# A change to a kernel

A Trainium2 kernel in raw Bass. Each change is traced through the code before it is run; then its result is given, and at the end why.

## The inputs

From the reference program:

~~~python
D_MODEL = 2048
BATCH = 1
SEQ = 512
DEPTH = 1
DEC_BATCH = 8
DEC_SEQ = 16
PAST_LEN = 256
CHUNK = 64
D_MIX = D_MODEL
D_A = D_MIX // 2
D_B = D_MIX - D_A
A_HEADS = 4
A_DV = D_A // A_HEADS
A_DQK = A_DV // 2
QK_W = 2 * A_HEADS * A_DQK
CONV_W = 4
B_GROUP = 16
B_GROUPS = D_B // B_GROUP
B_STATE = 64
D_FF = -(-8 * D_MODEL // (3 * 256)) * 256
N_IN = QK_W + 2 * D_A + 2 * A_HEADS + D_B
EPS = 1e-6
kernel_name = 'hymba_mlstm_s5_stream_step'
~~~

The reference program's inputs, by name, type and shape:

~~~text
x_prompt: float32 [1, 512, 2048]
x_sample: float32 [8, 16, 2048]
state_conv: float32 [1, 8, 3, 1024]
state_mlstm_c: float32 [1, 8, 4, 256, 128]
state_mlstm_n: float32 [1, 8, 4, 128]
state_mlstm_m: float32 [1, 8, 4]
state_s5_re: float32 [1, 8, 64, 64]
state_s5_im: float32 [1, 8, 64, 64]
g_pre_mix: float32 [1, 2048]
w_in: float32 [1, 2048, 4104]
w_conv: float32 [1, 4, 1024]
b_conv: float32 [1, 1024]
b_igate: float32 [1, 4]
b_fgate: float32 [1, 4]
g_mh: float32 [1, 1024]
s5_lam_re: float32 [1, 64, 64]
s5_lam_im: float32 [1, 64, 64]
s5_log_dt: float32 [1, 64]
s5_b_re: float32 [1, 64, 64, 16]
s5_b_im: float32 [1, 64, 64, 16]
s5_c_re: float32 [1, 64, 16, 64]
s5_c_im: float32 [1, 64, 16, 64]
s5_d: float32 [1, 1024]
w_glu: float32 [1, 1024, 1024]
b_glu: float32 [1, 1024]
w_out: float32 [1, 2048, 2048]
g_post_mix: float32 [1, 2048]
g_pre_ffn: float32 [1, 2048]
w_gate: float32 [1, 2048, 5632]
w_up: float32 [1, 2048, 5632]
w_down: float32 [1, 5632, 2048]
g_post_ffn: float32 [1, 2048]
~~~

## The kernel

This version passes the check below. Parts that the changes do not touch are left out, as marked.

~~~python
from contextlib import ExitStack
import numpy as np
import concourse.bass as bass
from concourse import mybir
from concourse.alu_op_type import AluOpType as ALU
F32 = mybir.dt.float32
F32R = mybir.dt.float32r
ACT = mybir.ActivationFunctionType
AX = mybir.AxisListType
P = 128
D = 2048
KT = D // P
SEQ, NB, DSEQ = 512, 8, 16
TT = (SEQ + NB * DSEQ) // P
T = TT * P
HALF = T // 2
SAMPLE = SEQ // P
H, DV, DQK = 4, 256, 128
VA1 = DV + 1
QK = 2 * H * DQK
DA = H * DV
DB = D - DA
CONV = 4
HIST = CONV - 1
G, GI, NS = 64, 16, 64
PAIRS = G // 2
FR = P // GI
STEPS = T // FR
PSTEPS = SEQ // FR
BP = 4
BLOCKS = PAIRS // BP
DFF = 5632
FB = 512
NFB = DFF // FB
EPS = 1e-6
UNIT = 2048
U_S5, U_QK, U_V, U_OG = 0, 8, 16, 24
U_GLU, U_OUT, U_FFN = 32, 36, 52
N_UNITS = U_FFN + 12 * NFB
COL_V, COL_OG, COL_GATE, COL_U = QK, QK + DA, QK + 2 * DA, QK + 2 * DA + 2 * H
MASKED = -1.0e30
ROUND = 12582912.0
TWO_PI = 2.0 * np.pi
# ... lines 44 to 46 left out
KB = 1024
GP = 12
GW = GP * (KT - 1) + P
R_CONV, R_BCONV, R_BGLU, R_GMH, R_S5D, R_HIST = 0, 4, 5, 6, 7, 8
NROWS = R_HIST + NB * HIST
def build(nc, a, o):
    base = nc.sbuf_base + (-nc.sbuf_base) % 32
    CONST, RING, R1, R2 = 0, 7 * KB, 55 * KB, 135 * KB
    def at(name, shape, offset, dtype=F32):
        return nc.alloc_sbuf_tensor_at(name, shape, dtype, offset=base + offset)
    place = [CONST]
    def const(name, shape, dtype=F32):
        t = at(name, shape, place[0], dtype)
        place[0] += -(-int(np.prod(shape[1:])) * 4 // 32) * 32
        assert place[0] <= 7 * KB, place[0]
        return t
# ... lines 63 to 66 left out
    conv_tail = const("conv_tail", [P, 8, 27])
    diag16 = const("diag16", [P, GI])
    n0 = const("n0", [P, NB, H])
    n_new = const("n_new", [P, NB, H])
    exp_neg_m = const("exp_neg_m", [P, TT, H])
    stat = const("stat", [P, 8, 20])
    bgate = const("bgate", [36, 1])
    m0s = const("m0s", [4, NB])
    decay = const("decay", [P, H, NB])
    vec = const("vec", [P, NROWS])
    raw = [at(f"raw{s}", [P, UNIT], RING + 8 * KB * s) for s in range(2)]
    w_hi = [at(f"w_hi{s}", [P, UNIT], RING + 16 * KB + 8 * KB * s, F32R) for s in range(2)]
    w_lo = [at(f"w_lo{s}", [P, UNIT], RING + 32 * KB + 8 * KB * s, F32R) for s in range(2)]
# ... lines 80 to 113 left out
    Q = R1 + 42 * KB + 256
# ... lines 115 to 126 left out
    s5_io = at("s5_io", [P, 2, 2, P], RING + 46 * KB)
# ... lines 128 to 155 left out
    mix = at("mix", [P, TT, D], R2)
    g_post = at("g_post", [P, D], R2 + 40 * KB)
    g_ffn = at("g_ffn", [P, D], R2 + 48 * KB)
    xres = [at(f"xres{s}", [P, D], place) for s, place in
            enumerate((R2 + 56 * KB, R2 + 64 * KB, RING + 32 * KB, RING + 40 * KB))]
# ... lines 161 to 169 left out
    def dram(name, shape):
        return nc.dram_tensor(name, shape, F32, kind="Internal").ap()
# ... lines 172 to 179 left out
    with ExitStack() as ctx:
        psum = ctx.enter_context(nc.psum_tensor("psum", [P, 8, 512], F32))
        def sem(name):
            return ctx.enter_context(nc.semaphore(name))
        raw_loaded = [sem(f"raw_loaded{s}") for s in range(2)]
        hi_ready, lo_ready = sem("hi_ready"), sem("lo_ready")
        pe_done = sem("pe_done")
# ... lines 187 to 189 left out
        ssq_ready, mean_ready, root_ready = sem("ssq_ready"), sem("mean_ready"), sem("root_ready")
# ... lines 191 to 200 left out
        tok_evac = sem("tok_evac")
# ... lines 202 to 207 left out
        u_loaded, s5_in = [sem(f"u_loaded{s}") for s in range(2)], sem("s5_in")
# ... lines 209 to 239 left out
        ha_stored, hrow_loaded = ([sem(f"ha_stored{s}") for s in range(2)],
                                  [sem(f"hrow_loaded{s}") for s in range(2)])
        oat_done, oat_hi, oat_lo = sem("oat_done"), sem("oat_hi"), sem("oat_lo")
        gate_ready, ob_first, ob_ready, ob_hi, ob_lo = (
            sem("gate_ready"), sem("ob_first"), sem("ob_ready"), sem("ob_hi"), sem("ob_lo"))
        gp_loaded, xr_loaded = sem("gp_loaded"), [sem(f"xr_loaded{s}") for s in range(4)]
        mix_normed, xr_ready, xr_stored = (
            sem("mix_normed"), sem("xr_ready"), [sem(f"xr_stored{s}") for s in range(4)])
        acc_zero, sg_ready, hid_ready, h_hi_ready, h_lo_ready = (
            sem("acc_zero"), sem("sg_ready"), sem("hid_ready"), sem("h_hi_ready"), sem("h_lo_ready"))
        last_loaded, ff_normed = sem("last_loaded"), sem("ff_normed")
        y_by_pool, y_by_dve = sem("y_by_pool"), sem("y_by_dve")
        res_stored = sem("res_stored")
        def step_slices(tile):
            if tile < SAMPLE:
                return a["x_prompt"][0, P * tile:P * (tile + 1), :]
            return a["x_sample"].rearrange("b t d -> (b t) d")
        w_in, w_glu, w_out = a["w_in"][0], a["w_glu"][0], a["w_out"][0]
        w_gate, w_up, w_down = a["w_gate"][0], a["w_up"][0], a["w_down"][0]
        def cols_of(w, col, width=P):
            return w[:, bass.ds(col, width)].rearrange("(k p) n -> p k n", p=P)
        def rows_of(w, row, col):
            return w[bass.ds(row, 4 * P), bass.ds(col, 512)].rearrange("(k p) n -> p k n", p=P)
        def as_unit(t, k):
            return t[:].rearrange("p (k n) -> p k n", k=k)
        def streams(t):
            return t[:, HIST + SEQ:].rearrange("p (b s) -> p b s", b=NB)
        def powers(eng, after, dst, tmp, first, matrix, pairs, sign):
            n = pairs.stop - pairs.start
            shape = [P, n, FR, GI]
            lr, li = (lbp[:, r, pairs, first:first + FR].unsqueeze(3).to_broadcast(shape) for r in range(2))
            xr, xi = (matrix[:, r, pairs, :].unsqueeze(2).to_broadcast(shape) for r in range(2))
            re, im = (dst[:, r, :, :].rearrange("p q (k i) -> p q k i", k=FR) for r in range(2))
            t = tmp[:].rearrange("p q (k i) -> p q k i", k=FR)
            add, sub = (ALU.add, ALU.subtract) if sign > 0 else (ALU.subtract, ALU.add)
            eng.tensor_tensor(re, lr, xr, ALU.mult)
            after(eng.tensor_tensor(t, li, xi, ALU.mult))
            after(eng.tensor_tensor(re, re, t, add))
            eng.tensor_tensor(im, lr, xi, ALU.mult)
            after(eng.tensor_tensor(t, li, xr, ALU.mult))
            return eng.tensor_tensor(im, im, t, sub)
        def input_powers(eng, after, k):
            return powers(eng, after, bpw[k % 2], btmp[k % 2], 0, bbar, slice(BP * k, BP * (k + 1)), -1)
        PIPE = [(stage, k - lag) for k in range(TT + 2) for stage, lag in (("sums", 0), ("split", 1))
                if 0 <= k - lag < TT]
        PIPE2 = [(stage, k - lag) for k in range(TT + 2)
                 for stage, lag in (("mix", 0), ("hidden", 1), ("split", 2)) if 0 <= k - lag < TT]
        s5_c = {0: a["s5_c_re"], 1: a["s5_c_im"]}
        s5_b = {0: a["s5_b_re"], 1: a["s5_b_im"]}
        s5_state = {0: a["state_s5_re"], 1: a["state_s5_im"]}
        ON_POOL, ON_DVE = (0, 2), (1, 3, 4)
        N_SMALL = 18
        block = ctx.enter_context(nc.Block())
        OUT_SMALL = 9
        def store_y(sp, t):
            dst = (o["y_prompt"][0, P * t:P * (t + 1), :] if t < SAMPLE else
                   o["y_sample"].rearrange("b t d -> (b t) d"))
            if t in ON_POOL:
                sp.wait_ge(y_by_pool, ON_POOL.index(t) + 1)
            else:
                sp.wait_ge(y_by_dve, ON_DVE.index(t) + 1)
            sp.dma_start(dst, xlast[t][:]).then_inc(res_stored, 16)
        @block.sync
        def _(sp):
            def load(n, s, src, k):
                sp.wait_ge(lo_ready, n - 1)
                sp.dma_start(as_unit(raw[s], k), src).then_inc(raw_loaded[s], 16)
            for t in (1, 3):
                sp.dma_start(xrow[t][:], step_slices(t)).then_inc(x_loaded[t], 16)
            for s in range(2):
                sp.dma_start(as_unit(raw[s], KT), cols_of(w_in, COL_U + P * s)).then_inc(raw_loaded[s], 16)
            with sp.Fori(1, 4) as i:
                for j in range(2):
# ... lines 313 to 322 left out
                for j in range(4):
                    load(4 * i + (U_V + j), j % 2, rows_of(w_in, 4 * P * j, 512 * i + COL_V), 4)
            def load_cpw(k):
                sp.dma_start(cpw[k % 2][:], cpw_dram[k]).then_inc(cpw_loaded[k % 2], 16)
            sp.wait_ge(cpw_stored, 16 * 2 * BLOCKS)
            sp.wait_ge(pe_done, 5 * U_GLU)
            load_cpw(0)
            for h in range(2):
                for r in range(FR):
                    sp.dma_start(u_in[GI * (7 - r):GI * (8 - r), G // 2 * h:G // 2 * (h + 1), :],
                                 u_dram[DB // 2 * h:DB // 2 * (h + 1), STEPS * r:STEPS * (r + 1)]
                                 .rearrange("(g i) c -> i g c", i=GI)).then_inc(u_loaded[h], 16)
            load_cpw(1)
            for r in range(2):
                sp.dma_start(s5_io[:, r, :, :],
                             s5_state[r][0].rearrange("b (a g) p -> (b a) (g p)", g=2)
                             .rearrange("(q x) p -> x q p", q=2)).then_inc(s5_in, 16)
            for k in range(BLOCKS):
                if k + 2 < BLOCKS:
                    sp.wait_ge(k_done, k + 1)
                    load_cpw(k + 2)
                sp.wait_ge(k_ready, 2 * k + 2)
                sp.dma_start(k_dram[k], kpad[k % 2][:]).then_inc(k_stored[k % 2], 16)
            def head_state(x, h, v):
                return x[0, :, h].rearrange("b (v p) d -> v p b d", v=2)[v]
            def load_c0(h):
                for v in range(2):
                    sp.dma_start(c0n[h % 2][:, v, :, :], head_state(a["state_mlstm_c"], h, v)
                                 ).then_inc(c0_loaded[h % 2], 16)
            def load_toep(k):
                sp.wait_ge(k_stored[k % 2], 16 * (k // 2 + 1))
                for r in range(FR):
                    sp.dma_start(toep[k % 4][GI * r:GI * (r + 1), :, :],
                                 k_dram[k].rearrange("(g j) c -> j g c", j=GI)[:, :, GI * r:GI * r + P]
                                 ).then_inc(toep_loaded[k % 4], 16)
            def load_og(t):
                sp.dma_start(og_in[t % 2][:].rearrange("p h v -> p (h v)"), og_dram[P * t:P * (t + 1), :]
                             ).then_inc(og_loaded[t % 2], 16)
# ... lines 361 to 388 left out
            def load_hrow(t):
                sp.dma_start(hrow[t % 2][:], ha_dram[P * t:P * (t + 1), :]).then_inc(hrow_loaded[t % 2], 16)
            def load_z(k):
                sp.wait_ge(y_stored[k % 2], 16 * FR * (k // 2 + 1))
                if k >= 2:
                    sp.wait_ge(z_loaded[k % 2], 16 * (k // 2))
                sp.dma_start(z[:, k, :], y_dram[P * k:P * (k + 1), :]).then_inc(z_loaded[k % 2], 16)
# ... lines 396 to 419 left out
            for t in range(4):
                if t + 2 < TT and t < 2:
                    sp.wait_ge(oat_done, 2 * t + 2)
                    load_hrow(t + 2)
                if t == 1:
                    sp.wait_ge(oat_done, 6)
                    load_hrow(4)
                if t < 2:
                    load(U_GLU + 2 + t, t % 2, cols_of(w_glu, 256 * (t + 2), 256), 8)
                else:
                    load(U_OUT + t - 2, t % 2, rows_of(w_out, 4 * P * (t - 2), 0), 4)
            for j in range(2, 4):
                load(U_OUT + j, j % 2, rows_of(w_out, 4 * P * j, 0), 4)
            with sp.Fori(1, 4) as i:
                for j in range(4):
                    load(4 * i + (U_OUT + j), j % 2, rows_of(w_out, 4 * P * j, 512 * i), 4)
            for s in range(2):
                sp.dma_start((g_post, g_ffn)[s][:], a[("g_post_mix", "g_pre_ffn")[s]].broadcast_to((P, D))
                             ).then_inc(gp_loaded, 16)
            for t in range(TT):
                if t == 2:
                    load(U_FFN, 0, cols_of(w_gate, 0), KT)
                    load(U_FFN + 1, 1, cols_of(w_up, 0), KT)
                if t == 2:
                    sp.wait_ge(pe_done, 5 * U_FFN)
                if t < 4:
                    sp.dma_start(xres[t][:], step_slices(t)).then_inc(xr_loaded[t], 16)
            for t in range(TT):
                sp.wait_ge(xr_ready, t + 1)
                sp.dma_start(x_dram[P * t:P * (t + 1), :], xres[t % 4][:]).then_inc(xr_stored[t % 4], 16)
                if t == 0:
                    sp.wait_ge(normed, TT + 1)
                    sp.wait_ge(xr_stored[0], 16)
                    sp.dma_start(xres[0][:], step_slices(4)).then_inc(xr_loaded[0], 16)
            for j in range(2, 8):
                load(U_FFN + j, j % 2, cols_of((w_gate, w_up)[j % 2], P * (j // 2)), KT)
            for j in range(4):
                load(U_FFN + 8 + j, j % 2, rows_of(w_down, 0, 512 * j), 4)
            with sp.Fori(1, NFB) as i:
# ... lines 459 to 461 left out
                for j in range(4):
                    load(12 * i + (U_FFN + 8 + j), j % 2, rows_of(w_down, FB * i, 512 * j), 4)
            sp.wait_ge(pe_done, 5 * (N_UNITS - 4))
            sp.dma_start(g_last[:], a["g_post_ffn"].broadcast_to((P, D))).then_inc(gp_loaded, 16)
            for s in range(4):
                sp.wait_ge(xr_stored[s], 32 if s == 0 else 16)
# ... lines 468 to 473 left out
        def _(pe):
            PARTS = ((0, 0), (0, 1), (1, 0))
            def transpose_rows(src, first):
                for q in range(4):
                    n = first + q
                    if n >= 4:
                        pe.wait_ge(tr_lo, n - 3)
                    for k in range(4):
                        m = pe.transpose(psum[:, q, P * k:P * (k + 1)],
                                         src[:, P * (4 * q + k):P * (4 * q + k + 1)], ident[:])
                    m.then_inc(tr_done, 1)
            def channel_unit(slot, bank, rows, kts=KT, part=0, rows_ready=None):
                w = (w_hi[slot], w_lo[slot])
                width = UNIT // kts
# ... lines 488 to 498 left out
                return m
            def row_unit(slot, rows, k0, first, last):
                w = (w_hi[slot], w_lo[slot])
                for t in range(TT):
                    for k in range(4):
                        for wp, rp in PARTS:
                            m = pe.matmul(psum[:, t, :], rows[rp][:, k0 + k, P * t:P * (t + 1)],
                                          w[wp][:, 512 * k:512 * (k + 1)],
                                          start=(first and k == 0 and wp == 0 and rp == 0),
                                          stop=(last and k == 3 and wp == 1))
                    m.then_inc(pe_done, 1)
            xt = (xt_hi, xt_lo)
            pe.wait_ge(const_ready, 3)
# ... lines 512 to 528 left out
            for j in range(2):
                pe.wait_ge(lo_ready, j + 1)
                channel_unit(j, 2 * j, xt).then_inc(pe_done, 5)
            with pe.Fori(1, 4) as i:
                for j in range(2):
                    pe.wait_ge(lo_ready, 2 * i + (j + 1))
                    pe.wait_ge(bank_free, 2 * i + (j - 1))
                    channel_unit(j, 2 * j, xt).then_inc(pe_done, 5)
            pe.wait_ge(gate_w_ready, 2)
            pe.wait_ge(small_ev, 2)
# ... lines 539 to 551 left out
            with pe.Fori(0, 4) as i:
                for j in range(2):
                    pe.wait_ge(lo_ready, 2 * i + (U_QK + j + 1))
                    pe.wait_ge(bank_free, 2 * i + (U_QK + j - 1))
                    channel_unit(j, 2 * j, xt).then_inc(pe_done, 5)
            pe.wait_ge(bank_free, 16)
            for j in range(4):
                pe.wait_ge(lo_ready, U_V + j + 1)
                row_unit(j % 2, xt, 4 * j, j == 0, j == 3)
            with pe.Fori(1, 4) as i:
                pe.wait_ge(tok_evac, 5 * i)
                for j in range(4):
                    pe.wait_ge(lo_ready, 4 * i + (U_V + j + 1))
# ... lines 565 to 569 left out
            m.then_inc(tail_done, 1)
            pe.wait_ge(s5_in, 32)
            for r in range(2):
                for q in range(2):
# ... lines 574 to 576 left out
            pe.wait_ge(tail_ev, 1)
            pe.wait_ge(tok_evac, 20)
            pe.wait_ge(s5_state_in, 2)
            def transpose_input(k):
                pe.wait_ge(bpw_ready[k % 2], k // 2 + 1)
                if k:
                    pe.wait_ge(bwt_ready, k)
                for r in range(2):
                    for q in range(BP):
                        m = pe.transpose(psum[:, 6 + r, P * q:P * (q + 1)], bpw[k % 2][:, r, q, :], ident[:])
                m.then_inc(bwt_done, 1)
# ... lines 588 to 736 left out
            def mlstm_to_channels(t):
                pe.wait_ge(hrow_loaded[t % 2], 16 * (t // 2 + 1))
                for q in range(2):
                    n = 2 * t + q
                    if n >= 4:
                        pe.wait_ge(oat_lo, n - 3)
                    for k in range(4):
                        m = pe.transpose(psum[:, 4 + n % 4, P * k:P * (k + 1)],
                                         hrow[t % 2][:, P * (4 * q + k):P * (4 * q + k + 1)], ident[:])
                    m.then_inc(oat_done, 1)
# ... lines 747 to 777 left out
            BANKS = [q % 8 if q < 16 else q - 12 for q in range(20)]
# ... lines 779 to 813 left out
        def _(act):
            chained = [0]
            def after(ins):
                chained[0] += 1
                ins.then_inc(act_chain, 1)
                act.wait_ge(act_chain, chained[0])
            def split(half, s):
                act.wait_ge(raw_loaded[s], 16 * half + 16)
                act.wait_ge(pe_done, 10 * half + (5 * s - 5))
                act.activation(w_hi[s][:], raw[s][:], ACT.Copy).then_inc(hi_ready, 1)
# ... lines 824 to 827 left out
            def small(dst, src):
                n_small[0] += 1
                act.dma_start(dst, src).then_inc(small_loaded, 16)
# ... lines 831 to 847 left out
            def rms_sums(n, src, scratch):
                act.activation(scratch, src, ACT.Square, accum_out=stat[:, 0, n:n + 1]).then_inc(ssq_ready, 1)
                act.wait_ge(mean_ready, n + 1)
                act.activation(stat[:, 2, n:n + 1], stat[:, 1, n:n + 1], ACT.Sqrt).then_inc(root_ready, 1)
            def tile_hi(dst, t, first):
                for q in range(4):
                    act.wait_ge(tr_done, first + q + 1)
                    act.activation(dst[:, 4 * q:4 * q + 4, P * t:P * (t + 1)],
                                   psum[:, q, :].rearrange("p (k n) -> p k n", k=4),
                                   ACT.Copy).then_inc(tr_hi, 1)
            for stage, t in PIPE:
# ... lines 859 to 863 left out
                if t == 0:
                    act.dma_start(xrow[0][:], step_slices(4)).then_inc(x_loaded[0], 16)
                if t in (2, 3):
                    act.wait_ge(raw_loaded[t - 2], 16)
# ... lines 868 to 885 left out
            with act.Fori(0, 4) as i:
                for j in range(2):
                    act.wait_ge(pe_done, 10 * i + (5 * j + 5))
                    act.wait_ge(u_stored[j], 16 * i + 16)
                    act.activation(u_out[j][:, :, 0:40],
# ... lines 891 to 912 left out
            with act.Fori(0, 4) as i:
                for j in range(2):
                    act.wait_ge(pe_done, 10 * i + (5 * (U_QK + j) + 5))
                    act.wait_ge(conv_read, 2 * i + (j + 1))
                    buf = conv_in[j]
# ... lines 918 to 929 left out
            with act.Fori(0, 2) as i:
                for j in range(4):
                    if j == 3:
                        for t in range(TT):
                            act.wait_ge(pe_done, 20 * i + (5 * (U_V + 3) + t + 1))
                            act.activation(va[:, t, bass.ds(2 * i, 2), 0:DV],
                                           psum[:, t, :].rearrange("p (h v) -> p h v", h=2),
                                           ACT.Copy).then_inc(tok_evac, 1)
                    split(2 * i + (U_V // 2 + 1 + j // 2), j % 2)
            for c in range(2):
                for j in range(4):
                    if j == 3:
                        for t in range(TT):
                            n = TT * c + t
                            act.wait_ge(pe_done, 5 * (U_OG + 4 * c + 3) + t + 1)
                            if n >= 2:
                                act.wait_ge(og_stored[n % 2], 16 * (n // 2))
                            act.activation(og_out[n % 2][:], psum[:, t, :], ACT.Sigmoid).then_inc(tok_evac, 1)
                            act.wait_ge(tok_evac, 10 + n + 1)
                            act.dma_start(og_dram[P * t:P * (t + 1), 512 * c:512 * (c + 1)],
                                          og_out[n % 2][:]).then_inc(og_stored[n % 2], 16)
# ... lines 951 to 991 left out
            def head_sums(t):
                act.wait_ge(num_evac, H * (t + 1))
                for h in range(H):
                    m = act.activation(sq_out[:], hraw[t % 2][:, h, 0:DV], ACT.Square,
                                       accum_out=stat[:, 4, 4 * t + h:4 * t + h + 1])
                    if h < H - 1:
                        after(m)
                m.then_inc(oa_sums, 1)
                act.wait_ge(oa_mean, t + 1)
                act.activation(stat[:, 6, 4 * t:4 * t + 4], stat[:, 5, 4 * t:4 * t + 4],
                               ACT.Sqrt).then_inc(oa_root, 1)
            def store_ha(t):
                act.wait_ge(oa_ready, t + 1)
                act.dma_start(ha_dram[P * t:P * (t + 1), :], og_in[t % 2][:].rearrange("p h v -> p (h v)")
                              ).then_inc(ha_stored[t % 2], 16)
# ... lines 1007 to 1052 left out
            for r in range(2):
                act.dma_start(o[("s5re_p", "s5im_p")[r]][0, 0].rearrange("(a g) p -> a (g p)", g=2),
                              s5p_out[:, r, :]).then_inc(out_stored, 16)
                act.dma_start(o[("s5re_s", "s5im_s")[r]][0].rearrange("b (a g) p -> (b a) (g p)", g=2)
                              .rearrange("(q x) p -> x q p", q=2), s5_io[:, r, :, :]).then_inc(out_stored, 16)
            def z_part(c):
                if 0 <= c < BLOCKS:
                    act.wait_ge(z_loaded[c % 2], 16 * (c // 2 + 1))
                    act.activation(z[:, c, :], z[:, c, :], ACT.Gelu_apprx_tanh).then_inc(z_ready, 1)
                if c >= 1:
                    act.wait_ge(z_ready, c)
                    act.activation(z_hi[:, c - 1, :], z[:, c - 1, :], ACT.Copy).then_inc(z_hi_ready, 1)
# ... lines 1065 to 1078 left out
            def mlstm_tile(t):
                for q in range(2):
                    n = 2 * t + q
                    act.wait_ge(oat_done, n + 1)
                    for k in range(4):
                        m = act.activation(ot_hi[:, 4 * q + k, P * t:P * (t + 1)],
                                           psum[:, 4 + n % 4, P * k:P * (k + 1)], ACT.Copy,
                                           scale=chan[:, 4 * q + k, R_GMH:R_GMH + 1])
                    m.then_inc(oat_hi, 1)
            mlstm_tile(0)
            mlstm_tile(1)
            for j in range(4):
                for c in range(2):
                    n = 2 * j + c
                    act.wait_ge(pe_done, 5 * (U_GLU + j) + 2 + 3 * c)
                    act.activation(psum[:, 2 * c:2 * c + 2, 0:HALF], psum[:, 2 * c:2 * c + 2, 0:HALF],
                                   ACT.Sigmoid, bias=chan[:, n, R_BGLU:R_BGLU + 1]).then_inc(gate_ready, 1)
                    act.wait_ge(ob_ready, n + 1)
                    act.activation(ot_hi[:, 8 + n, :], ob[:], ACT.Copy).then_inc(ob_hi, 1)
                split((U_GLU + 2 + j) // 2, j % 2)
                if j + 2 < TT:
                    mlstm_tile(j + 2)
            def out_chunk(i, last=False):
                for j in range(4):
                    if j == 3:
                        for t in range(TT):
                            act.wait_ge(pe_done, 20 * i + (5 * (U_OUT + 3) + t + 1))
                            act.activation(mix[:, t, bass.ds(512 * i, 512)], psum[:, t, :],
                                           ACT.Copy).then_inc(tok_evac, 1)
                    if not (last and j >= 2):
                        split(2 * i + (U_OUT // 2 + 1 + j // 2), j % 2)
            with act.Fori(0, 3) as i:
                out_chunk(i)
            out_chunk(3, last=True)
            act.wait_ge(tok_evac, 40)
            n = TT
            for stage, t in PIPE2:
                if stage == "mix":
                    rms_sums(n, mix[:, t, :], psum[:, 4:8, :])
                elif stage == "hidden":
                    act.wait_ge(xr_ready, t + 1)
                    rms_sums(n, xres[t % 4][:], psum[:, 4:8, :])
                else:
                    tile_hi(ht_hi, t, 4 * TT + 4 * t)
                    if t >= 3:
                        split(U_FFN // 2, t - 3)
                n += stage != "split"
            for s in range(2):
                act.wait_ge(xr_stored[s], 16 * (2 - s))
            def ffn_block(i, last=False):
                for j in range(12):
                    p = j // 2
                    bank = 4 * (p % 2)
                    if j < 8 and j % 2 == 0:
                        act.wait_ge(pe_done, 60 * i + (5 * (U_FFN + j) + 5))
                        if p:
                            act.wait_ge(hid_ready, 8 * i + 2 * p)
                        for h in range(2):
                            act.activation(sg[:, h, :], psum[:, bank + h, 0:HALF], ACT.Silu).then_inc(sg_ready, 1)
                    elif j < 8:
                        for h in range(2):
                            act.wait_ge(hid_ready, 8 * i + (2 * p + h + 1))
                            if p == 0 and h == 0:
                                act.wait_ge(pe_done, 60 * i + 5 * U_FFN)
                            act.activation(h_hi[:, p, HALF * h:HALF * (h + 1)], hid[:, h, :],
                                           ACT.Copy).then_inc(h_hi_ready, 1)
                    if not (last and j >= 10):
                        split(6 * i + ((U_FFN + 2 + j) // 2), j % 2)
# ... lines 1147 to 1149 left out
            for t in range(TT):
                act.wait_ge(tok_evac, 40 + 20 * NFB - TT + t + 1)
                rms_sums(3 * TT + t, acc[:, t, :], psum[:, 0:4, :])
        @block.vector
        def _(dve):
            chained = [0]
            def after(ins):
                chained[0] += 1
                ins.then_inc(dve_chain, 1)
                dve.wait_ge(dve_chain, chained[0])
            def split(n, s):
                dve.wait_ge(hi_ready, n + 1)
                dve.tensor_tensor(w_lo[s][:], raw[s][:], w_hi[s][:].bitcast(F32),
                                  ALU.subtract).then_inc(lo_ready, 1)
            def rms_factor(n):
                dve.wait_ge(ssq_ready, n + 1)
                dve.tensor_scalar(stat[:, 1, n:n + 1], stat[:, 0, n:n + 1], 1.0 / D, EPS, ALU.mult,
                                  ALU.add).then_inc(mean_ready, 1)
                dve.wait_ge(root_ready, n + 1)
                after(dve.reciprocal(stat[:, 3, n:n + 1], stat[:, 2, n:n + 1]))
                return stat[:, 3, n:n + 1]
            def tile_lo(hi, lo, t, first):
                for q in range(4):
                    dve.wait_ge(tr_hi, first + q + 1)
                    cols = (slice(None), slice(4 * q, 4 * q + 4), slice(P * t, P * (t + 1)))
                    dve.tensor_tensor(lo[cols], psum[:, q, :].rearrange("p (k n) -> p k n", k=4),
                                      hi[cols].bitcast(F32), ALU.subtract).then_inc(tr_lo, 1)
            for stage, t in PIPE:
                if stage == "sums":
                    f = rms_factor(t)
                    if t == 0:
                        dve.wait_ge(g_loaded, 16)
                    dve.scalar_tensor_tensor(out=xrow[t % 4][:], in0=xrow[t % 4][:], scalar=f, in1=gbc[:],
                                             op0=ALU.mult, op1=ALU.mult).then_inc(normed, 1)
                    continue
                tile_lo(xt_hi, xt_lo, t, 4 * t)
# ... lines 1186 to 1200 left out
            def v(n):
                return dis[:, n, :]
            def tt(out, x, y, op):
                after(dve.tensor_tensor(v(out), v(x), v(y), op))
# ... lines 1205 to 1243 left out
            STEPS_CONV = 9
# ... lines 1245 to 1327 left out
            for j in range(3):
                split(U_OG + 5 + j, (5 + j) % 2)
            dve.wait_ge(pe_done, 5 * U_GLU)
            dve.memset(bdiag[0][:], 0.0)
            after(dve.memset(bdiag[1][:], 0.0))
            def block_diagonal(k):
                if k >= 2:
                    dve.wait_ge(k_done, k - 1)
                for g in range(2):
                    dve.tensor_copy(bdiag[k % 2][64 * g:64 * g + 64, :, :, GI * g:GI * (g + 1)],
                                    bbar[64 * g:64 * g + 64, :, BP * k:BP * (k + 1), :]).then_inc(bdiag_ready, 1)
# ... lines 1339 to 1365 left out
            def head_norm(t):
# ... lines 1367 to 1375 left out
                after(dve.tensor_tensor(mean, mean, f, ALU.mult))
                dve.tensor_scalar(mean, mean, 1.0 / DV, EPS, ALU.mult, ALU.add).then_inc(oa_mean, 1)
                dve.wait_ge(oa_root, t + 1)
                after(dve.reciprocal(stat[:, 6, 4 * t:4 * t + 4], stat[:, 6, 4 * t:4 * t + 4]))
# ... lines 1380 to 1441 left out
            def z_lo_part(c):
                dve.wait_ge(z_hi_ready, c + 1)
                dve.tensor_tensor(z_lo[:, c, :], z[:, c, :], z_hi[:, c, :].bitcast(F32),
                                  ALU.subtract).then_inc(z_lo_ready, 1)
# ... lines 1446 to 1450 left out
            def mlstm_tile(t):
                for q in range(2):
                    n = 2 * t + q
                    dve.wait_ge(oat_hi, n + 1)
                    for k in range(4):
                        kt = 4 * q + k
                        m = dve.scalar_tensor_tensor(
                            out=ot_lo[:, kt, P * t:P * (t + 1)], in0=psum[:, 4 + n % 4, P * k:P * (k + 1)],
                            scalar=chan[:, kt, R_GMH:R_GMH + 1],
                            in1=ot_hi[:, kt, P * t:P * (t + 1)].bitcast(F32), op0=ALU.mult, op1=ALU.subtract)
                    m.then_inc(oat_lo, 1)
            mlstm_tile(0)
            mlstm_tile(1)
            for j in range(4):
                for c in range(2):
                    n = 2 * j + c
                    dve.wait_ge(gate_ready, n + 1)
                    if n:
                        dve.wait_ge(ob_lo, n)
                    for h in range(2):
                        fr = slice(4 * h, 4 * h + 4)
# ... lines 1472 to 1478 left out
                    dve.tensor_tensor(ot_lo[:, 8 + n, :], ob[:], ot_hi[:, 8 + n, :].bitcast(F32),
                                      ALU.subtract).then_inc(ob_lo, 1)
                split(U_GLU + 2 + j, j % 2)
                if j + 2 < TT:
                    mlstm_tile(j + 2)
            with dve.Fori(0, 3) as i:
                for j in range(4):
                    split(4 * i + (U_OUT + 2 + j), j % 2)
            for j in range(2):
                split(U_FFN - 2 + j, j)
            dve.wait_ge(gp_loaded, 32)
            n = TT
            for stage, t in PIPE2:
                if stage == "mix":
                    f = rms_factor(n)
                    dve.scalar_tensor_tensor(out=mix[:, t, :], in0=mix[:, t, :], scalar=f, in1=g_post[:],
                                             op0=ALU.mult, op1=ALU.mult).then_inc(mix_normed, 1)
                elif stage == "hidden":
                    f = rms_factor(n)
                    dve.scalar_tensor_tensor(out=mix[:, t, :], in0=xres[t % 4][:], scalar=f, in1=g_ffn[:],
                                             op0=ALU.mult, op1=ALU.mult).then_inc(normed, 1)
                else:
                    tile_lo(ht_hi, ht_lo, t, 4 * TT + 4 * t)
                    if t >= 3:
                        dve.wait_ge(xr_stored[t - 1], 16)
                        split(U_FFN + t - 3, t - 3)
                n += stage != "split"
            def ffn_block(i, last=False):
                for j in range(12):
                    p = j // 2
                    bank = 4 * (p % 2)
                    if j < 8 and j % 2:
                        dve.wait_ge(pe_done, 60 * i + (5 * (U_FFN + j) + 5))
                        for h in range(2):
                            dve.wait_ge(sg_ready, 8 * i + (2 * p + h + 1))
                            if p:
                                dve.wait_ge(h_lo_ready, 8 * i + 2 * p)
                            dve.tensor_tensor(hid[:, h, :], sg[:, h, :], psum[:, bank + 2 + h, 0:HALF],
                                              ALU.mult).then_inc(hid_ready, 1)
                        for h in range(2):
                            dve.wait_ge(h_hi_ready, 8 * i + (2 * p + h + 1))
                            cols = (slice(None), p, slice(HALF * h, HALF * (h + 1)))
                            dve.tensor_tensor(h_lo[cols], hid[:, h, :], h_hi[cols].bitcast(F32),
                                              ALU.subtract).then_inc(h_lo_ready, 1)
                    if j >= 8:
                        for t in range(TT):
                            q = TT * (j - 8) + t
                            if last and j == 11 and t >= 2:
                                finish(t - 2)
                            dve.wait_ge(pe_done, 60 * i + (5 * (U_FFN + j) + t + 1))
                            if q == 0:
                                dve.wait_ge(tok_evac, 20 * i + 40)
                            bank = q % 8 if q < 16 else q - 12
                            cols = slice(512 * (j - 8), 512 * (j - 7))
                            dve.tensor_tensor(acc[:, t, cols], acc[:, t, cols], psum[:, bank, :],
                                              ALU.add).then_inc(tok_evac, 1)
                    if not (last and j >= 10):
                        split(12 * i + (U_FFN + 2 + j), j % 2)
            def finish(t):
                f = rms_factor(3 * TT + t)
                if t == 0:
                    dve.wait_ge(gp_loaded, 48)
                m = dve.scalar_tensor_tensor(out=acc[:, t, :], in0=acc[:, t, :], scalar=f, in1=g_last[:],
                                             op0=ALU.mult, op1=ALU.mult)
                if t in ON_POOL:
                    m.then_inc(ff_normed, 1)
                    return
                after(m)
                dve.wait_ge(last_loaded, 16 * TT)
                dve.tensor_tensor(xlast[t][:], xlast[t][:], acc[:, t, :], ALU.add).then_inc(y_by_dve, 1)
# ... lines 1549 to 1555 left out
        def _(pool):
            chained = [0]
            def after(ins):
                chained[0] += 1
                ins.then_inc(pool_chain, 1)
                pool.wait_ge(pool_chain, chained[0])
# ... lines 1562 to 1573 left out
            def cmul(dst, x, y, tmp):
                pool.tensor_tensor(dst[0], x[0], y[0], ALU.mult)
                after(pool.tensor_tensor(tmp, x[1], y[1], ALU.mult))
                after(pool.tensor_tensor(dst[0], dst[0], tmp, ALU.subtract))
                pool.tensor_tensor(dst[1], x[0], y[1], ALU.mult)
                after(pool.tensor_tensor(tmp, x[1], y[0], ALU.mult))
                after(pool.tensor_tensor(dst[1], dst[1], tmp, ALU.add))
# ... lines 1581 to 1593 left out
            for n in range(2 * BLOCKS):
# ... lines 1595 to 1599 left out
                pool.dma_start(cpw_dram[n // 2][:, :, 2 * (n % 2):2 * (n % 2) + 2, :], cpw_out[:]
                               ).then_inc(cpw_stored, 16)
            pool.wait_ge(pe_done, 5 * U_GLU)
            after(pool.memset(sel[:], 0.0))
            pool.affine_select(out=sel[:], in_=sel[:], compare_op=ALU.not_equal, fill=1.0, base=0,
# ... lines 1605 to 1612 left out
            def advance(dst, state, tmp, done):
                shape = list(state.shape)
                lam = [lam8[:, r, :, :] if len(shape) == 3 else
                       lam8[:, r, :, :].unsqueeze(3).to_broadcast(shape) for r in range(2)]
                pool.tensor_tensor(tmp[0], lam[0], state, ALU.mult).then_inc(scan_step, 1)
                pool.tensor_tensor(tmp[1], lam[1], state[:, ::-1], ALU.mult).then_inc(scan_step, 1)
                pool.wait_ge(scan_step, done + 1)
                pool.tensor_tensor(dst, dst, tmp[0], ALU.add).then_inc(scan_step, 1)
                pool.wait_ge(scan_step, done + 3)
                pool.tensor_tensor(dst, dst, tmp[1], ALU.add).then_inc(scan_step, 1)
                pool.wait_ge(scan_step, done + 4)
# ... lines 1624 to 1631 left out
            for t in range(TT):
                pool.wait_ge(mix_normed, t + 1)
                pool.wait_ge(xr_loaded[t % 4], 16 * (t // 4 + 1))
                pool.tensor_tensor(xres[t % 4][:], xres[t % 4][:], mix[:, t, :], ALU.add).then_inc(xr_ready, 1)
            pool.wait_ge(tr_done, 8 * TT)
            pool.memset(acc[:].rearrange("p t d -> p (t d)"), 0.0).then_inc(acc_zero, 1)
# ... lines 1638 to 1641 left out
_INS = ["x_prompt", "x_sample", "state_conv", "state_mlstm_c", "state_mlstm_n", "state_mlstm_m",
# ... lines 1643 to 1646 left out
_OUTS = {"y_prompt": (1, SEQ, D), "y_sample": (NB, DSEQ, D),
# ... lines 1648 to 1651 left out
def kernel(**inputs):
# ... lines 1653 to 1656 left out
    for name in _INS:
        x = np.ascontiguousarray(inputs[name])
        arrays[f"in_{name}"] = x
        ins[name] = nc.dram_tensor(f"in_{name}", x.shape, mybir.dt.from_np(x.dtype), kind="ExternalInput").ap()
    for name, shape in _OUTS.items():
        outs[name] = nc.dram_tensor(f"out_{name}", shape, F32, kind="ExternalOutput").ap()
# ... lines 1663 to 1666 left out
~~~

## The check

Each version is built for the chip and then run in the instruction-level simulator with its race detector on. The run must end, and the outputs must be finite and agree with the reference within bounds. A version can fail by a data race, a semaphore race, a deadlock, NaN or inf, wrong values, a read of memory that it has not written, or a refusal by the build. The simulator fills memory that was never written with NaN and refuses most reads of bytes that still belong to an earlier tile.

## Change 1, to the kernel above

~~~diff
--- before.py
+++ after.py
@@ -70,6 +70,7 @@
     n_new = const("n_new", [P, NB, H])
     exp_neg_m = const("exp_neg_m", [P, TT, H])
     stat = const("stat", [P, 8, 20])
+    mix_sq = const("mix_sq", [P, 4, TT])
     bgate = const("bgate", [36, 1])
     m0s = const("m0s", [4, NB])
     decay = const("decay", [P, H, NB])
@@ -243,6 +244,7 @@
         gate_ready, ob_first, ob_ready, ob_hi, ob_lo = (
             sem("gate_ready"), sem("ob_first"), sem("ob_ready"), sem("ob_hi"), sem("ob_lo"))
         gp_loaded, xr_loaded = sem("gp_loaded"), [sem(f"xr_loaded{s}") for s in range(4)]
+        mix_copied = sem("mix_copied")
         mix_normed, xr_ready, xr_stored = (
             sem("mix_normed"), sem("xr_ready"), [sem(f"xr_stored{s}") for s in range(4)])
         acc_zero, sg_ready, hid_ready, h_hi_ready, h_lo_ready = (
@@ -282,8 +284,8 @@
             return powers(eng, after, bpw[k % 2], btmp[k % 2], 0, bbar, slice(BP * k, BP * (k + 1)), -1)
         PIPE = [(stage, k - lag) for k in range(TT + 2) for stage, lag in (("sums", 0), ("split", 1))
                 if 0 <= k - lag < TT]
-        PIPE2 = [(stage, k - lag) for k in range(TT + 2)
-                 for stage, lag in (("mix", 0), ("hidden", 1), ("split", 2)) if 0 <= k - lag < TT]
+        PIPE2 = [(stage, k - lag) for k in range(TT + 1)
+                 for stage, lag in (("hidden", 0), ("split", 1)) if 0 <= k - lag < TT]
         s5_c = {0: a["s5_c_re"], 1: a["s5_c_im"]}
         s5_b = {0: a["s5_b_re"], 1: a["s5_b_im"]}
         s5_state = {0: a["state_s5_re"], 1: a["state_s5_im"]}
@@ -326,6 +328,10 @@
                 sp.dma_start(cpw[k % 2][:], cpw_dram[k]).then_inc(cpw_loaded[k % 2], 16)
             sp.wait_ge(cpw_stored, 16 * 2 * BLOCKS)
             sp.wait_ge(pe_done, 5 * U_GLU)
+            for r in range(2):
+                sp.dma_start(s5_io[:, r, :, :],
+                             s5_state[r][0].rearrange("b (a g) p -> (b a) (g p)", g=2)
+                             .rearrange("(q x) p -> x q p", q=2)).then_inc(s5_in, 16)
             load_cpw(0)
             for h in range(2):
                 for r in range(FR):
@@ -333,10 +339,6 @@
                                  u_dram[DB // 2 * h:DB // 2 * (h + 1), STEPS * r:STEPS * (r + 1)]
                                  .rearrange("(g i) c -> i g c", i=GI)).then_inc(u_loaded[h], 16)
             load_cpw(1)
-            for r in range(2):
-                sp.dma_start(s5_io[:, r, :, :],
-                             s5_state[r][0].rearrange("b (a g) p -> (b a) (g p)", g=2)
-                             .rearrange("(q x) p -> x q p", q=2)).then_inc(s5_in, 16)
             for k in range(BLOCKS):
                 if k + 2 < BLOCKS:
                     sp.wait_ge(k_done, k + 1)
@@ -430,20 +432,21 @@
                     load(U_OUT + t - 2, t % 2, rows_of(w_out, 4 * P * (t - 2), 0), 4)
             for j in range(2, 4):
                 load(U_OUT + j, j % 2, rows_of(w_out, 4 * P * j, 0), 4)
+            sp.wait_ge(ob_lo, 8)
+            sp.wait_ge(oat_done, 2 * TT)
+            for s in range(2):
+                sp.dma_start((g_post, g_ffn)[s][:], a[("g_post_mix", "g_pre_ffn")[s]].broadcast_to((P, D))
+                             ).then_inc(gp_loaded, 16)
+            for t in range(2):
+                sp.dma_start(xres[t][:], step_slices(t)).then_inc(xr_loaded[t], 16)
             with sp.Fori(1, 4) as i:
                 for j in range(4):
                     load(4 * i + (U_OUT + j), j % 2, rows_of(w_out, 4 * P * j, 512 * i), 4)
-            for s in range(2):
-                sp.dma_start((g_post, g_ffn)[s][:], a[("g_post_mix", "g_pre_ffn")[s]].broadcast_to((P, D))
-                             ).then_inc(gp_loaded, 16)
-            for t in range(TT):
-                if t == 2:
-                    load(U_FFN, 0, cols_of(w_gate, 0), KT)
-                    load(U_FFN + 1, 1, cols_of(w_up, 0), KT)
-                if t == 2:
-                    sp.wait_ge(pe_done, 5 * U_FFN)
-                if t < 4:
-                    sp.dma_start(xres[t][:], step_slices(t)).then_inc(xr_loaded[t], 16)
+            load(U_FFN, 0, cols_of(w_gate, 0), KT)
+            load(U_FFN + 1, 1, cols_of(w_up, 0), KT)
+            sp.wait_ge(pe_done, 5 * U_FFN)
+            for t in range(2, 4):
+                sp.dma_start(xres[t][:], step_slices(t)).then_inc(xr_loaded[t], 16)
             for t in range(TT):
                 sp.wait_ge(xr_ready, t + 1)
                 sp.dma_start(x_dram[P * t:P * (t + 1), :], xres[t % 4][:]).then_inc(xr_stored[t % 4], 16)
@@ -1098,31 +1101,37 @@
                 split((U_GLU + 2 + j) // 2, j % 2)
                 if j + 2 < TT:
                     mlstm_tile(j + 2)
+            def mix_root(t):
+                act.wait_ge(mean_ready, TT + t + 1)
+                act.activation(stat[:, 2, TT + t:TT + t + 1], stat[:, 1, TT + t:TT + t + 1],
+                               ACT.Sqrt).then_inc(root_ready, 1)
             def out_chunk(i, last=False):
                 for j in range(4):
                     if j == 3:
                         for t in range(TT):
                             act.wait_ge(pe_done, 20 * i + (5 * (U_OUT + 3) + t + 1))
                             act.activation(mix[:, t, bass.ds(512 * i, 512)], psum[:, t, :],
-                                           ACT.Copy).then_inc(tok_evac, 1)
+                                           ACT.Copy).then_inc(mix_copied, 1)
+                            act.wait_ge(mix_copied, 5 * i + (t + 1))
+                            act.activation(psum[:, t, :], psum[:, t, :], ACT.Square,
+                                           accum_out=mix_sq[:, bass.ds(i, 1), t]).then_inc(tok_evac, 1)
+                            if last and t:
+                                mix_root(t - 1)
                     if not (last and j >= 2):
                         split(2 * i + (U_OUT // 2 + 1 + j // 2), j % 2)
             with act.Fori(0, 3) as i:
                 out_chunk(i)
             out_chunk(3, last=True)
             act.wait_ge(tok_evac, 40)
-            n = TT
+            mix_root(TT - 1)
             for stage, t in PIPE2:
-                if stage == "mix":
-                    rms_sums(n, mix[:, t, :], psum[:, 4:8, :])
-                elif stage == "hidden":
+                if stage == "hidden":
                     act.wait_ge(xr_ready, t + 1)
-                    rms_sums(n, xres[t % 4][:], psum[:, 4:8, :])
+                    rms_sums(2 * TT + t, xres[t % 4][:], psum[:, 4:8, :])
                 else:
                     tile_hi(ht_hi, t, 4 * TT + 4 * t)
                     if t >= 3:
                         split(U_FFN // 2, t - 3)
-                n += stage != "split"
             for s in range(2):
                 act.wait_ge(xr_stored[s], 16 * (2 - s))
             def ffn_block(i, last=False):
@@ -1161,8 +1170,8 @@
                 dve.wait_ge(hi_ready, n + 1)
                 dve.tensor_tensor(w_lo[s][:], raw[s][:], w_hi[s][:].bitcast(F32),
                                   ALU.subtract).then_inc(lo_ready, 1)
-            def rms_factor(n):
-                dve.wait_ge(ssq_ready, n + 1)
+            def rms_factor(n, sums):
+                dve.wait_ge(ssq_ready, sums + 1)
                 dve.tensor_scalar(stat[:, 1, n:n + 1], stat[:, 0, n:n + 1], 1.0 / D, EPS, ALU.mult,
                                   ALU.add).then_inc(mean_ready, 1)
                 dve.wait_ge(root_ready, n + 1)
@@ -1176,7 +1185,7 @@
                                       hi[cols].bitcast(F32), ALU.subtract).then_inc(tr_lo, 1)
             for stage, t in PIPE:
                 if stage == "sums":
-                    f = rms_factor(t)
+                    f = rms_factor(t, t)
                     if t == 0:
                         dve.wait_ge(g_loaded, 16)
                     dve.scalar_tensor_tensor(out=xrow[t % 4][:], in0=xrow[t % 4][:], scalar=f, in1=gbc[:],
@@ -1487,14 +1496,19 @@
             for j in range(2):
                 split(U_FFN - 2 + j, j)
             dve.wait_ge(gp_loaded, 32)
-            n = TT
+            for t in range(TT):
+                n = TT + t
+                dve.wait_ge(tok_evac, 35 + t + 1)
+                after(dve.tensor_reduce(stat[:, 0, n:n + 1], mix_sq[:, :, t], AX.X, ALU.add))
+                dve.tensor_scalar(stat[:, 1, n:n + 1], stat[:, 0, n:n + 1], 1.0 / D, EPS, ALU.mult,
+                                  ALU.add).then_inc(mean_ready, 1)
+                dve.wait_ge(root_ready, n + 1)
+                after(dve.reciprocal(stat[:, 3, n:n + 1], stat[:, 2, n:n + 1]))
+                dve.scalar_tensor_tensor(out=mix[:, t, :], in0=mix[:, t, :], scalar=stat[:, 3, n:n + 1],
+                                         in1=g_post[:], op0=ALU.mult, op1=ALU.mult).then_inc(mix_normed, 1)
             for stage, t in PIPE2:
-                if stage == "mix":
-                    f = rms_factor(n)
-                    dve.scalar_tensor_tensor(out=mix[:, t, :], in0=mix[:, t, :], scalar=f, in1=g_post[:],
-                                             op0=ALU.mult, op1=ALU.mult).then_inc(mix_normed, 1)
-                elif stage == "hidden":
-                    f = rms_factor(n)
+                if stage == "hidden":
+                    f = rms_factor(2 * TT + t, TT + t)
                     dve.scalar_tensor_tensor(out=mix[:, t, :], in0=xres[t % 4][:], scalar=f, in1=g_ffn[:],
                                              op0=ALU.mult, op1=ALU.mult).then_inc(normed, 1)
                 else:
@@ -1502,7 +1516,6 @@
                     if t >= 3:
                         dve.wait_ge(xr_stored[t - 1], 16)
                         split(U_FFN + t - 3, t - 3)
-                n += stage != "split"
             def ffn_block(i, last=False):
                 for j in range(12):
                     p = j // 2
@@ -1535,7 +1548,7 @@
                     if not (last and j >= 10):
                         split(12 * i + (U_FFN + 2 + j), j % 2)
             def finish(t):
-                f = rms_factor(3 * TT + t)
+                f = rms_factor(3 * TT + t, 2 * TT + t)
                 if t == 0:
                     dve.wait_ge(gp_loaded, 48)
                 m = dve.scalar_tensor_tensor(out=acc[:, t, :], in0=acc[:, t, :], scalar=f, in1=g_last[:],
~~~

### Trace

1. The diff, hunk by hunk.
- Constants: `mix_sq` [P, 4, TT] F32, 80 bytes, rounded to 96.
- New semaphore `mix_copied`.
- `PIPE2` loses its "mix" stage; hidden has lag 0, split lag 1.
- SP: the `s5_io` loads move ahead of `load_cpw(0)`.
- SP: loads of `g_post`, `g_ffn`, `xres[0]`, `xres[1]` move ahead of the out-projection Fori, behind `ob_lo` 8 and `oat_done` 10. FFN loads and `xres[2]`, `xres[3]` follow the Fori.
- ACT: `mix_root`; `out_chunk` copies with `mix_copied`, squares PSUM in place with `accum_out` in `mix_sq`, then increments `tok_evac`.
- ACT PIPE2: `rms_sums(2 * TT + t, ...)`.
- DVE: `rms_factor(n, sums)`, a separate mix loop, new indices in hidden and `finish`.

2. Constant space. The printed allocations sum to 864+64+128+128+96+640+32+32+128+128 = 2240 bytes of 7168. Lines 63 to 66 are left out, so the total cannot be formed. Growth is 96 bytes.

3. `s5_io` move. It lies at RING+46..48 KiB, the tail of `w_lo[1]` (RING+40..48). Could unit 31 still be read there? Both old and new positions stand after `sp.wait_ge(pe_done, 5 * U_GLU)`, so units 0..31 are finished. Between the positions only DMA issues stand, with no wait in `load_cpw` or the `u_in` loads. No guard is lost. PE still waits `s5_in` 32, the full two increments.

4. Early loads, liveness. Targets are R2+40..72 KiB. What earlier data can be alive? Before them SP executes `load(U_OUT + 3, ...)`, which waits `lo_ready` 38, meaning unit 37 was split. DVE does `split(U_GLU + 2 + j)` with j=3 after all eight `ob_lo` increments and after `mlstm_tile(4)` at j=2. The eighth `ob_lo` follows the last `gate_ready`, which follows `pe_done` for unit 35, so GLU matmul reads are over. ACT's reads of `ob` precede DVE's `ob_lo` by DVE's read of `ot_hi`. `oat_done` 10 ends PE's reads of `hrow`.

5. The old position had `lo_ready` 50. What did that add? It implied PE through unit 47, hence reads of `ot_hi`/`ot_lo`. Their allocation is left out. Each is 16·640·4 = 40 KiB, and R1 spans 55..135 KiB, exactly 80 KiB; mix is also written during the out projection at R2..R2+40. The printed sizes point to R1, but this placement is not printed. State-output DMA buffers are in the same position; an `out_stored` wait does not appear in the removed block either.

6. Could the new SP waits lock? `oat_done` 10 needs `load_hrow(4)`, issued at t=1 earlier on SP. `ob_lo` 8 needs unit 35, loaded at t=1. Neither needs unit 40 or later. The line `load(U_OUT + j` for 39 already waited beyond `ob_lo` 8, so no cycle arises.

7. `xres[2]`, `xres[3]` lie on RING+32..48, the `w_lo` slots. `sp.wait_ge(pe_done, 5 * U_FFN)` = 260 still precedes them. `load(52)` waits `lo_ready` 51 and `load(53)` 52; DVE splits 50 and 51 before its mix loop. DVE's later `split(U_FFN + t - 3)` keeps `xr_stored[t - 1]`.

8. `out_chunk` by hand. Entry `tok_evac` is 20. i=0, t=0: copy bank 0, `mix_copied` 1, wait 1, Square, `tok_evac` 21. i=1, t=2: `mix_copied` 8, wait 5+3=8. i=3, t=4: wait 20; `tok_evac` 40. Does Square overwrite PSUM while Copy reads it? The self-wait closes that. Can PE refill a bank before Square? PE's out code is partly left out; in its V form it waits `tok_evac` 5·i, and here the increment sits on Square, the last access. The count per chunk remains 5.

9. Operands. Square reads and writes fp32 PSUM, one bank of 512, legal for ScalarE. `mix_sq[:, bass.ds(i, 1), t]` is [P, 1], in SBUF, offset 5i+t elements, at most 19 of 20. The four partials occupy distinct words, all written before the DVE reduction. The Trainium skill (ScalarE activation tables) gives accumulation as a sum of fp32 results along the free dimension, so 4 × 512 covers D = 2048.

10. DVE reduction. For t, it waits `tok_evac` 35+t+1: chunk 3 reaches 20+15+t+1, the Square of that t. Earlier chunks come before on ACT. `mix_sq[:, :, t]` is [P, 4], step 5, output [P, 1]. `after` closes the same-engine read of `stat[:, 0, n]`, and the mean is published only afterwards. The Trainium skill's VectorE page warns that a same-engine read after write is stale without a semaphore; reciprocal to scalar also has `after`.

11. Handshake in the last chunk. ACT first splits 50 and 51 at j=0 and j=1 (2·25+0, 2·25+1). DVE therefore passes its final splits and reaches the mix loop. Could `mix_root(0)` block PE evacuation forever? ACT issues it after Square t=1; DVE t=0 needs only `tok_evac` 36, already met, and gives `mean_ready` 6. `mix_root(0)` waits 5+0+1 = 6, gives `root_ready` 6, and DVE waits n+1 = 6. t=3: mean 9, root 9. t=4: after `tok_evac` 40, mean 10, root 10. `gp_loaded` 32 comes from loads issued before the Fori. No cycle appears.

12. In-place normalization of `mix[:, t, :]`: its four copies completed before the respective Squares. ACT meanwhile writes other t slices. `g_post` is covered by `gp_loaded`, and Pool waits `mix_normed`.

13. Hidden counts. Entering: `ssq_ready` 5 (the mix stage no longer adds), mean and root 10. t=0: n=10, `ssq_ready` 6 against sums+1 = TT+0+1 = 6; mean 11 against 11; root 11. t=4: ssq 10, mean 15. `finish` t=0: n=15, sums 10, wait 11; mean 16. t=4: ssq 15, root 20. Columns 10..19 fit stat's 20.

14. PIPE2 order. k=0 hidden 0; k=1 hidden 1, split 0; k=5 split 4. Hidden 4 needs `xr_loaded[0]` 32, for which SP needs `xr_ready` 1, `normed` 6 and the store. All come from hidden 0 and Pool tile 0, with no dependence on hidden 4. Pool gets all `mix_normed` from the independent loop. Scratch banks 4:8 start after `tok_evac` 40; transposes use banks 0..3, whose normalized rows depend on hidden work after Square.

15. Scratch reuse by consecutive hidden stages: each ACT call waits `mean_ready`, which DVE raises after that Square's `ssq_ready`. The write-after-write is ordered. Removed rms mix stages carried no other wait that split relied on; `xr_stored` waits remain.

16. Forecast weighing: counts, banks and handshakes close. The riskiest new access is the early DMA into R2+40..72 KiB, closed by `ob_lo` 8, `oat_done` 10 and the implied `lo_ready` 38; residual doubt lies with unprinted aliases. A pass is expected.

Verdict before the run: it passes the check (chance of passing: 80 in 100).

### Result

The version passed the check.

## Why change 1 passed

A near version deadlocked:

~~~text
DeadlockException: Deadlock detected!
simulate(): machine quiescent with 25 timeline(s) still parked — deadlock:
  core 0 I-4123: parked on SemWait { wait: SyncWait { sync_type: semaphore, id: 115, ant_name: Some("normed"), wait_mode: sem_ge_imm, wait_value: Some(6), wait_reg: None }, receive_overhead_ns: 12 }
  core 0 I-6363: parked on SemWait { wait: SyncWait { sync_type: semaphore, id: 116, ant_name: Some("tr_done"), wait_mode: sem_ge_imm, wait_value: Some(21), wait_reg: None }, receive_overhead_ns: 8 }
[cut]
~~~

From that version to this one:

~~~diff
--- before.py
+++ after.py
@@ -1510,6 +1510,4 @@
                 if stage == "hidden":
                     f = rms_factor(2 * TT + t, TT + t)
-                elif stage == "hidden":
-                    f = rms_factor(n)
                     dve.scalar_tensor_tensor(out=mix[:, t, :], in0=xres[t % 4][:], scalar=f, in1=g_ffn[:],
                                              op0=ALU.mult, op1=ALU.mult).then_inc(normed, 1)
~~~

The easiest place to break is the hidden stage of the DVE loop. Under `if stage == "hidden":`, the normalization must stay with `f = rms_factor(2 * TT + t, TT + t)`, because its `.then_inc(normed, 1)` feeds other engines.

The input loop leaves `normed` at TT = 5. Hidden tile 0 raises it to 6, which SP needs in `sp.wait_ge(normed, TT + 1)` before loading tile 4 into `xres[0]`.

The near version had a second `elif stage == "hidden":` with `f = rms_factor(n)`. Python never enters a repeated condition, so the `scalar_tensor_tensor` and its increment were never built. `normed` stopped at 5. The message shows I-4123 parked on `normed` at 6, and I-6363 on `tr_done` at 21. The latter is the first count `tile_hi(ht_hi, 0, 4 * TT)` asks for. PE's transposes likely wait on `normed` too, but those lines are left out, and the message does not name the engines.

In this version `rms_factor` also fits its counts: hidden tile 0 waits `ssq_ready` 6 and `root_ready` 11, and ACT raises both. The deciding rule comes from code and message: a wait needs a built instruction that increments its semaphore far enough.

The trace in hindsight. The forecast was right. Steps 13 and 14 decided it: `ssq_ready` 6, `mean_ready` 11 and `root_ready` 11 for hidden tile 0, then `normed` 6 as SP's need before the reload, supplied by hidden 0. The near run confirms how much rests on that increment, although the trace does not quote it. Steps 4, 5 and 16 rested on unprinted placements for the early DMA into R2, and step 8 on PE's partly left-out out-projection. The pass settles those doubts for the simulator only; a chip was not run.

To carry over. When a change removes a stage from a branched loop and splits a shared counter, check that each remaining branch can be reached and still holds the compute instruction and its increment, then recount the first wait on every engine that needs it.
